# A grid of scratch fp32r matmul sequences over operand offsets, run once between the first FFN and the mixer of layer 0

A Trainium2 kernel in Tile, reviewed for correctness before it was run.

## The reference

~~~python
import math
import jax, jax.numpy as jnp
from jax import lax
import numpy as np
D_MODEL = 1024
BATCH = 1
SEQ = 256
DEPTH = 2
MEM_LEN = 256
N_MEM_HEADS = 4
MEM_HEAD_DIM = D_MODEL // N_MEM_HEADS
D_FF = 2816
MIX_WIDTH = D_MODEL
GROUP_WIDTH = MIX_WIDTH // 4
MLSTM_HEADS = 4
MLSTM_HEAD_DIM = GROUP_WIDTH // MLSTM_HEADS
MLSTM_CHUNK = 64
CONV_WIDTH = 4
POOL_GROUPS = 4
POOL_WINDOWS = (2, 4, 8, 16)
POOL_GROUP_DIM = GROUP_WIDTH // POOL_GROUPS
DIL_HEADS = 4
DIL_HEAD_DIM = GROUP_WIDTH // DIL_HEADS
DIL_PATTERNS = ((128, 1), (512, 4), (2048, 16))
DIFF_HEADS = 4
DIFF_HEAD_DIM = GROUP_WIDTH // DIFF_HEADS
DIFF_QK_HALF = DIFF_HEAD_DIM // 2
ATTN_BLOCK = 128
T5_BUCKETS = 32
T5_MAX_DIST = 2048
N_BIAS_HEADS = DIL_HEADS + DIFF_HEADS
IN_WIDTHS = (GROUP_WIDTH, GROUP_WIDTH, GROUP_WIDTH, GROUP_WIDTH, MLSTM_HEADS, MLSTM_HEADS,
             GROUP_WIDTH,
             GROUP_WIDTH, GROUP_WIDTH, GROUP_WIDTH,
             GROUP_WIDTH, GROUP_WIDTH, GROUP_WIDTH)
IN_WIDTH = sum(IN_WIDTHS)
RMS_EPS = 1e-6
SUBLN_EPS = 1e-5
kernel_name = "hybrid_parallel_groups_mlstm_pool_dilated_diff"
def _rms_norm(x, g, eps=RMS_EPS):
    xf = x.astype(jnp.float32)
    y = xf * lax.rsqrt(jnp.mean(xf * xf, axis=-1, keepdims=True) + eps)
    return (y * g.astype(jnp.float32)).astype(x.dtype)
def _swiglu(u, w_gate, w_up, w_down):
    return (jax.nn.silu(u @ w_gate) * (u @ w_up)) @ w_down
def _split_cols(z, widths):
    out, off = [], 0
    for w in widths:
        out.append(z[..., off:off + w])
        off += w
    return out
def _t5_bucket(dist):
    max_exact = T5_BUCKETS // 2
    d = jnp.maximum(dist, 1).astype(jnp.float32)
    large = max_exact + (jnp.log(d / max_exact) / math.log(T5_MAX_DIST / max_exact)
                         * (T5_BUCKETS - max_exact)).astype(jnp.int32)
    large = jnp.minimum(large, T5_BUCKETS - 1)
    return jnp.where(dist < max_exact, dist, large)
def _causal_conv(u, w, b):
    K, S = w.shape[0], u.shape[1]
    up = jnp.pad(u, ((0, 0), (K - 1, 0), (0, 0)))
    out = b
    for j in range(K):
        out = out + up[:, j:j + S] * w[j]
    return out
def _mlstm(q, k, v, o, ig, fg, conv_w, conv_b, gate_b, norm_g):
    B, S, _ = q.shape
    H, dh, L = MLSTM_HEADS, MLSTM_HEAD_DIM, MLSTM_CHUNK
    f32 = jnp.float32
    qk = jax.nn.silu(_causal_conv(jnp.concatenate([q, k], axis=-1), conv_w, conv_b))
    q, k = qk[..., :GROUP_WIDTH], qk[..., GROUP_WIDTH:]
    nc = S // L
    def to_chunks(t):
        return t.astype(f32).reshape(B, nc, L, H, dh).transpose(1, 0, 3, 2, 4)
    def gate_chunks(t):
        return t.reshape(B, nc, L, H).transpose(1, 0, 3, 2)
    qc, kc, vc = to_chunks(q), to_chunks(k) * (dh ** -0.5), to_chunks(v)
    gb = gate_b.astype(f32)
    igc = gate_chunks(ig.astype(f32) + gb[:H])
    lfc = gate_chunks(jax.nn.log_sigmoid(fg.astype(f32) + gb[H:]))
    causal = jnp.tril(jnp.ones((L, L), dtype=bool))
    def step(carry, xs):
        C, n, m = carry
        qq, kk, vv, ii, lf = xs
        b = jnp.cumsum(lf, axis=-1)
        dmat = b[..., :, None] - b[..., None, :] + ii[..., None, :]
        dmat = jnp.where(causal, dmat, -jnp.inf)
        inter_log = b + m[..., None]
        m_t = jnp.maximum(inter_log, jnp.max(dmat, axis=-1))
        inter_w = jnp.exp(inter_log - m_t)
        sc = jnp.einsum('bhtd,bhsd->bhts', qq, kk) * jnp.exp(dmat - m_t[..., None])
        num = inter_w[..., None] * jnp.einsum('bhtd,bhde->bhte', qq, C) \
            + jnp.einsum('bhts,bhse->bhte', sc, vv)
        den = inter_w * jnp.einsum('bhtd,bhd->bht', qq, n) + jnp.sum(sc, axis=-1)
        hh = num / jnp.maximum(jnp.abs(den), jnp.exp(-m_t))[..., None]
        b_last = b[..., -1]
        m_new = m_t[..., -1]
        w_s = jnp.exp(b_last[..., None] - b + ii - m_new[..., None])
        carry_w = jnp.exp(b_last + m - m_new)
        C_new = carry_w[..., None, None] * C + jnp.einsum('bhs,bhsd,bhse->bhde', w_s, kk, vv)
        n_new = carry_w[..., None] * n + jnp.einsum('bhs,bhsd->bhd', w_s, kk)
        return (C_new, n_new, m_new), hh
    init = (jnp.zeros((B, H, dh, dh), f32), jnp.zeros((B, H, dh), f32), jnp.zeros((B, H), f32))
    _, hc = lax.scan(step, init, (qc, kc, vc, igc, lfc))
    hs = hc.transpose(1, 0, 3, 2, 4).reshape(B, S, H, dh)
    mu = jnp.mean(hs, axis=-1, keepdims=True)
    var = jnp.mean(jnp.square(hs - mu), axis=-1, keepdims=True)
    hn = (hs - mu) * lax.rsqrt(var + RMS_EPS) * norm_g.astype(f32).reshape(H, dh)
    y = hn.reshape(B, S, H * dh) * jax.nn.sigmoid(o.astype(f32))
    return y.astype(o.dtype)
def _multiscale_pool(u, w_grp, scale):
    B, S, _ = u.shape
    G, c = POOL_GROUPS, POOL_GROUP_DIM
    f32 = jnp.float32
    ug = u.astype(f32).reshape(B, S, G, c)
    cs = jnp.pad(jnp.cumsum(ug, axis=1), ((0, 0), (1, 0), (0, 0), (0, 0)))
    t = jnp.arange(S)[:, None]
    win = jnp.array(POOL_WINDOWS, dtype=jnp.int32)[None, :]
    lo = jnp.maximum(t + 1 - win, 0)
    g = jnp.arange(G)[None, :]
    total = cs[:, 1:] - cs[:, lo, g]
    mean = total / jnp.minimum(t + 1, win).astype(f32)[None, :, :, None]
    y = jnp.einsum('bsgc,gcd->bsgd', mean - ug, w_grp.astype(f32))
    return (y.reshape(B, S, G * c) * scale.astype(f32)).astype(u.dtype)
def _dilated_branch(q, k, v, bias, dil, n_back):
    B, S, H, dh = q.shape
    f32 = jnp.float32
    L = S // dil
    blk = n_back
    nb = -(-L // blk)
    Lp = nb * blk
    def to_blocks(t):
        t = t.reshape(B, L, dil, H, dh).transpose(0, 2, 3, 1, 4)
        t = jnp.pad(t, ((0, 0), (0, 0), (0, 0), (0, Lp - L), (0, 0)))
        return t.reshape(B, dil, H, nb, blk, dh)
    def with_prev(t):
        prev = jnp.pad(t, ((0, 0), (0, 0), (0, 0), (1, 0), (0, 0), (0, 0)))[:, :, :, :nb]
        return jnp.concatenate([prev, t], axis=4)
    qb = to_blocks(q)
    kb = with_prev(to_blocks(k))
    vb = with_prev(to_blocks(v)).astype(f32)
    s = jnp.einsum('brhnqc,brhnkc->brhnqk', qb, kb).astype(f32) * (dh ** -0.5)
    qi = jnp.arange(blk)[:, None]
    kj = jnp.arange(2 * blk)[None, :]
    delta = qi + blk - kj
    key_idx = jnp.arange(nb)[:, None, None] * blk - blk + kj[None]
    valid = ((delta >= 0) & (delta <= n_back))[None] & (key_idx >= 0)
    s = s + bias[:, jnp.clip(delta, 0, n_back)][None, None, :, None]
    s = jnp.where(valid[None, None, None], s, -jnp.inf)
    m = jnp.max(s, axis=-1, keepdims=True)
    p = jnp.exp(s - m)
    l = jnp.sum(p, axis=-1)
    o = jnp.einsum('brhnqk,brhnkc->brhnqc', p, vb) / l[..., None]
    lse = m[..., 0] + jnp.log(l)
    o = o.reshape(B, dil, H, Lp, dh)[:, :, :, :L].transpose(0, 3, 1, 2, 4).reshape(B, S, H, dh)
    lse = lse.reshape(B, dil, H, Lp)[:, :, :, :L].transpose(0, 3, 1, 2).reshape(B, S, H)
    return o, lse
def _dilated_attention(q, k, v, dil_biases):
    B, S, H, dh = q.shape
    outs, lses = [], []
    for (w, d), b in zip(DIL_PATTERNS, dil_biases):
        o, lse = _dilated_branch(q, k, v, b, d, w // d)
        outs.append(o)
        lses.append(lse)
    wts = jax.nn.softmax(jnp.stack(lses), axis=0)
    o = jnp.sum(wts[..., None] * jnp.stack(outs), axis=0)
    return o.reshape(B, S, H * dh).astype(q.dtype)
def _diff_attention(q, k, v, lam_vecs, subln_g, bias_by_dist, lam_init):
    B, S, H, dv = q.shape
    dk = DIFF_QK_HALF
    f32 = jnp.float32
    scale = dk ** -0.5
    lv = lam_vecs.astype(f32)
    lam = jnp.exp(jnp.sum(lv[0] * lv[1])) - jnp.exp(jnp.sum(lv[2] * lv[3])) + lam_init
    kh = k.transpose(0, 2, 1, 3)
    k1, k2 = kh[..., :dk], kh[..., dk:]
    vh = v.transpose(0, 2, 1, 3).astype(f32)
    nq = S // ATTN_BLOCK
    qb = q.transpose(0, 2, 1, 3).reshape(B, H, nq, ATTN_BLOCK, 2 * dk).transpose(2, 0, 1, 3, 4)
    key_pos = jnp.arange(S)
    def block(args):
        qblk, start = args
        dist = start + jnp.arange(ATTN_BLOCK)[:, None] - key_pos[None, :]
        causal = dist >= 0
        bias = bias_by_dist[:, jnp.clip(dist, 0, S - 1)]
        def attn_map(qq, kk):
            s = jnp.einsum('bhqd,bhkd->bhqk', qq, kk).astype(f32) * scale + bias
            return jax.nn.softmax(jnp.where(causal, s, -jnp.inf), axis=-1)
        a = attn_map(qblk[..., :dk], k1) - lam * attn_map(qblk[..., dk:], k2)
        return jnp.einsum('bhqk,bhkd->bhqd', a, vh)
    o = lax.map(block, (qb, jnp.arange(nq) * ATTN_BLOCK))
    o = o.transpose(1, 0, 3, 2, 4).reshape(B, S, H, dv)
    o = o * lax.rsqrt(jnp.mean(o * o, axis=-1, keepdims=True) + SUBLN_EPS) * subln_g.astype(f32)
    o = o * (1.0 - lam_init)
    return o.reshape(B, S, H * dv).astype(q.dtype)
def _hybrid_mixer(u, w_in, w_out, conv_w, conv_b, gate_b, mlstm_g, pool_w, pool_scale,
                  dil_biases, lam_vecs, subln_g, diff_bias, lam_init):
    B, S, _ = u.shape
    z = u @ w_in
    qa, ka, va, oa, ia, fa, pb, qc, kc, vc, qd, kd, vd = _split_cols(z, IN_WIDTHS)
    ya = _mlstm(qa, ka, va, oa, ia, fa, conv_w, conv_b, gate_b, mlstm_g)
    yb = _multiscale_pool(pb, pool_w, pool_scale)
    yc = _dilated_attention(qc.reshape(B, S, DIL_HEADS, DIL_HEAD_DIM),
                            kc.reshape(B, S, DIL_HEADS, DIL_HEAD_DIM),
                            vc.reshape(B, S, DIL_HEADS, DIL_HEAD_DIM), dil_biases)
    yd = _diff_attention(qd.reshape(B, S, DIFF_HEADS, DIFF_HEAD_DIM),
                         kd.reshape(B, S, DIFF_HEADS, DIFF_HEAD_DIM),
                         vd.reshape(B, S, DIFF_HEADS, DIFF_HEAD_DIM),
                         lam_vecs, subln_g, diff_bias, lam_init)
    y = jnp.concatenate([ya, yb, yc, yd], axis=-1)
    return y @ w_out
def _cross_attention(u, mem_n, wq, wkv, wo):
    B, S, D = u.shape
    M = mem_n.shape[1]
    q = (u @ wq).reshape(B, S, N_MEM_HEADS, MEM_HEAD_DIM)
    kv = mem_n @ wkv
    k = kv[..., :D].reshape(B, M, N_MEM_HEADS, MEM_HEAD_DIM)
    v = kv[..., D:].reshape(B, M, N_MEM_HEADS, MEM_HEAD_DIM)
    s = jnp.einsum('bshd,bmhd->bhsm', q, k).astype(jnp.float32) * (MEM_HEAD_DIM ** -0.5)
    p = jax.nn.softmax(s, axis=-1)
    o = jnp.einsum('bhsm,bmhd->bshd', p, v.astype(jnp.float32)).astype(u.dtype)
    return o.reshape(B, S, D) @ wo
def setup_inputs(seed: int = 0) -> dict:
    key = jax.random.key(seed)
    keys = jax.random.split(key, 40)
    counter = [0]
    f32 = jnp.float32
    Lr, D, F = DEPTH, D_MODEL, D_FF
    def next_key():
        kk = keys[counter[0]]
        counter[0] += 1
        return kk
    def nrm(shape, scale):
        return jax.random.normal(next_key(), shape, f32) * scale
    def gain(shape):
        return 1.0 + 0.05 * jax.random.normal(next_key(), shape, f32)
    fgate_init = jnp.broadcast_to(jnp.linspace(3.0, 6.0, MLSTM_HEADS, dtype=f32), (Lr, MLSTM_HEADS))
    return {
        "x": nrm((BATCH, SEQ, D), 1.0),
        "mem": nrm((BATCH, MEM_LEN, D), 1.0),
        "t5_bias": nrm((T5_BUCKETS, N_BIAS_HEADS), 0.5),
        "ffn1_norm": gain((Lr, D)),
        "ffn1_w_gate": nrm((Lr, D, F), D ** -0.5),
        "ffn1_w_up": nrm((Lr, D, F), D ** -0.5),
        "ffn1_w_down": nrm((Lr, F, D), F ** -0.5),
        "mix_norm": gain((Lr, D)),
        "w_in": nrm((Lr, D, IN_WIDTH), D ** -0.5),
        "mlstm_conv_w": nrm((Lr, CONV_WIDTH, 2 * GROUP_WIDTH), CONV_WIDTH ** -0.5),
        "mlstm_conv_b": nrm((Lr, 2 * GROUP_WIDTH), 0.02),
        "mlstm_gate_b": jnp.concatenate([nrm((Lr, MLSTM_HEADS), 0.1),
                                         fgate_init + nrm((Lr, MLSTM_HEADS), 0.1)], axis=-1),
        "mlstm_norm": gain((Lr, GROUP_WIDTH)),
        "pool_w": nrm((Lr, POOL_GROUPS, POOL_GROUP_DIM, POOL_GROUP_DIM), POOL_GROUP_DIM ** -0.5),
        "pool_scale": gain((Lr, GROUP_WIDTH)),
        "diff_lambda": nrm((Lr, 4, DIFF_QK_HALF), 0.1),
        "diff_subln": gain((Lr, DIFF_HEAD_DIM)),
        "w_out": nrm((Lr, MIX_WIDTH, D), MIX_WIDTH ** -0.5),
        "xattn_norm": gain((Lr, D)),
        "mem_norm": gain((Lr, D)),
        "xattn_wq": nrm((Lr, D, D), D ** -0.5),
        "xattn_wkv": nrm((Lr, D, 2 * D), D ** -0.5),
        "xattn_wo": nrm((Lr, D, D), D ** -0.5),
        "ffn2_norm": gain((Lr, D)),
        "ffn2_w_gate": nrm((Lr, D, F), D ** -0.5),
        "ffn2_w_up": nrm((Lr, D, F), D ** -0.5),
        "ffn2_w_down": nrm((Lr, F, D), F ** -0.5),
        "final_norm": gain((D,)),
    }
def reference(x, mem, t5_bias, ffn1_norm, ffn1_w_gate, ffn1_w_up, ffn1_w_down, mix_norm, w_in,
              mlstm_conv_w, mlstm_conv_b, mlstm_gate_b, mlstm_norm, pool_w, pool_scale,
              diff_lambda, diff_subln, w_out, xattn_norm, mem_norm, xattn_wq, xattn_wkv, xattn_wo,
              ffn2_norm, ffn2_w_gate, ffn2_w_up, ffn2_w_down, final_norm):
    S = x.shape[1]
    dil_biases = [t5_bias[_t5_bucket(jnp.arange(w // d + 1) * d), :DIL_HEADS].T
                  for (w, d) in DIL_PATTERNS]
    diff_bias = t5_bias[_t5_bucket(jnp.arange(S)), DIL_HEADS:].T
    h = x
    for l in range(DEPTH):
        lam_init = 0.8 - 0.6 * math.exp(-0.3 * l)
        h = h + 0.5 * _swiglu(_rms_norm(h, ffn1_norm[l]), ffn1_w_gate[l], ffn1_w_up[l], ffn1_w_down[l])
        h = h + _hybrid_mixer(_rms_norm(h, mix_norm[l]), w_in[l], w_out[l],
                              mlstm_conv_w[l], mlstm_conv_b[l], mlstm_gate_b[l], mlstm_norm[l],
                              pool_w[l], pool_scale[l], dil_biases,
                              diff_lambda[l], diff_subln[l], diff_bias, lam_init)
        h = h + _cross_attention(_rms_norm(h, xattn_norm[l]), _rms_norm(mem, mem_norm[l]),
                                 xattn_wq[l], xattn_wkv[l], xattn_wo[l])
        h = h + 0.5 * _swiglu(_rms_norm(h, ffn2_norm[l]), ffn2_w_gate[l], ffn2_w_up[l], ffn2_w_down[l])
    return _rms_norm(h, final_norm)
_drawn_inputs = setup_inputs
def setup_inputs(seed=0):
    import zlib
    import numpy as np
    out = dict(_drawn_inputs(seed))
    spreads = {}
    factors = {'mlstm_conv_b': 7.697,
     'mlstm_norm': 3.524,
     'xattn_norm': 8.0,
     'mem_norm': 6.288,
     'ffn2_norm': 3.642}
    for name, (base, spread) in spreads.items():
        noise = np.random.default_rng([zlib.crc32(name.encode()), seed]).standard_normal(out[name].shape)
        drawn = base * np.exp(spread * noise) if base else spread * noise
        out[name] = __import__('jax').numpy.asarray(drawn.astype(out[name].dtype))
    for name, factor in factors.items():
        out[name] = (out[name] * factor).astype(out[name].dtype)
    return out
~~~

## The kernel before

This version passed the check below.

Parts that the change does not touch are left out, as marked.

~~~python
import math
from contextlib import ExitStack
import numpy as np
import concourse.bass as bass
import concourse.tile as tile
from concourse import mybir
from concourse._compat import with_exitstack
F32 = mybir.dt.float32
F32R = mybir.dt.float32r
BF16 = mybir.dt.bfloat16
AF = mybir.ActivationFunctionType
ALU = mybir.AluOpType
AX = mybir.AxisListType
L = 2
T = 256
D = 1024
KD = D // 128
FF = 2816
NG = FF // 256
KF = FF // 128
GW = 256
PAD_X, PAD_W = 48, 32
EPS = 1e-6
SUB_EPS = 1e-5
NEG = -1e30
SLAB = 1040
SPLIT = 2176
PLACES = {"pair": (1048, 8), "triple": (1080, 24), "moving": (1080, 56), "wide": (1096, 56)}
Z_OFF = {"qa": 0, "ka": 256, "va": 512, "oa": 768, "ia": 1024, "fa": 1028, "pb": 1032,
         "qc": 1288, "kc": 1544, "vc": 1800, "qd": 2056, "kd": 2312, "vd": 2568}
Z_ORDER = ["qa", "ka", "va+ia", "oa+fa", "qd", "kd", "vd", "qc", "kc", "vc", "pb"]
KV_EARLY = ["K0", "K1", "K2", "K3", "V0", "V1", "V2"]
KV_LATE = ["V3"]
OUT_ORDER = [0, 1, 2, 3, 6, 7, 4, 5]
MIX_ORDER = """qa  ka  va+ia cq  oa+fa ck gates  qd  kd rows  vd cols  qc ms0 mem  kc ds0  vc mp0 mp1 ds1  pb ms2 df0
    K0 mp2 mp3 dp0 df1 mout  K1 ds2 dp1  K2 mgain df2  K3 pool ds3 mback  V0 df3 dp2 cs0  V1 dp3 dout cf0 cf1 pout
    V2 dgain cs2""".split()
OUT_HOOKS = {0: ("cp0", "dback"), 1: ("cf2", "cf3"), 2: ("cp2",), 3: ("cout",)}
C_PER_LAYER = 66
C_FFN1, C_MIX, C_XATT, C_MEM, C_FFN2, C_CONVW, C_CONVB, C_MLN, C_POOL, C_SUB = \
    0, 8, 16, 24, 32, 40, 56, 60, 62, 64
C_FINAL = L * C_PER_LAYER
N_CHAN = C_FINAL + 8
def slab_plan():
    plan = []
    for l in range(L):
        for f in ("ffn1", "ffn2"):
            if f == "ffn2":
                plan += [("z:" + u, l, i, 1024) for i in range(2) for u in Z_ORDER[:2]]
                plan += [("z:" + u, l, i, 1040 if "+" in u else 1024) for u in Z_ORDER[2:] for i in range(2)]
                plan += [("kv:" + u, l, i, 1024) for u in KV_EARLY for i in range(2)]
                plan += [("w_out", l, k, 1024) for k in range(KD)]
                plan += [("kv:" + u, l, i, 1024) for u in KV_LATE for i in range(2)]
                plan += [("wq:%d" % hd, l, i, 1024) for i in range(2) for hd in range(2)]
                plan += [("wq:%d" % hd, l, i, 1024) for hd in range(2, 4) for i in range(2)]
                plan += [("wo", l, k, 1024) for k in range(KD)]
            plan += [(f + ":%s:0" % a, l, i, 1024) for i in range(2) for a in "gu"]
            plan += [(f + ":%s:%d" % (a, g), l, i, 1024) for g in range(1, NG) for a in "gu" for i in range(2)]
            plan += [(f + ":dn", l, i, 1024) for i in range(NG * 2)]
    return plan
def kind(u, l, i):
    if "+" in u:
        return "wide"
    if u in ("z:vd", "z:vc") or u.startswith("kv:V"):
        return "moving"
    if u[:2] in ("z:", "kv") or u in ("w_out", "wo") or (u == "ffn2:dn" and l == L - 1 and i >= NG * 3 // 2):
        return "triple"
    return "pair"
def fold(w):
    k, n = w.shape
    return w.reshape(k // 128, 128, n).transpose(1, 0, 2)
def lay_out(inp):
    a = {n: np.asarray(v) for n, v in inp.items()}
    f = np.float32
    parts = []
    cache = {}
    def once(key, fn):
        if key not in cache:
            cache[key] = fn()
        return cache[key]
    def part(u, l, i):
        if u.startswith("ffn"):
            name, kind = u.split(":")[:2]
            if kind in "gu":
                g = int(u.split(":")[2])
                w = once((name, kind, l), lambda: fold(a[name + ("_w_gate" if kind == "g" else "_w_up")][l]))
                return w[:, 4 * i:4 * i + 4, g * 256:g * 256 + 256]
            wd = once((name, "d", l), lambda: np.ascontiguousarray(
                fold(a[name + "_w_down"][l]).reshape(128, KF, 4, 256).transpose(0, 2, 1, 3)).reshape(128, KF * 4, 256))
            return wd[:, 4 * i:4 * i + 4]
        if u.startswith("z:"):
            w = once(("z", l), lambda: fold(a["w_in"][l]))
            cols = [w[:, 4 * i:4 * i + 4, Z_OFF[n]:Z_OFF[n] + (4 if n in ("ia", "fa") else 256)]
                    for n in u[2:].split("+")]
            return np.concatenate(cols, axis=2)
        if u.startswith("kv:"):
            w = once(("kv", l), lambda: fold(a["xattn_wkv"][l]))
            c = int(u[4]) * 256 + (D if u[3] == "V" else 0)
            return w[:, 4 * i:4 * i + 4, c:c + 256]
        if u.startswith("wq:"):
            w = once(("wq", l), lambda: fold(a["xattn_wq"][l]))
            c = int(u[3:]) * 256
            return w[:, 4 * i:4 * i + 4, c:c + 256]
        w = once((u, l), lambda: fold(a[{"w_out": "w_out", "wo": "xattn_wo"}[u]][l]))
        i = OUT_ORDER[i] if u == "w_out" else i
        return w[:, i:i + 1]
    plan = slab_plan()
    wall = np.empty(128 * sum(p[3] for p in plan), f)
    o = 0
    for u, l, i, n in plan:
        wall[o:o + 128 * n] = part(u, l, i).reshape(-1)
        o += 128 * n
    chan = np.zeros((128, N_CHAN), f)
    def col(c, v):
        v = v.reshape(-1, 128).T
        chan[:, c:c + v.shape[1]] = v
    for l in range(L):
        b = l * C_PER_LAYER
        col(b + C_FFN1, a["ffn1_norm"][l])
        col(b + C_MIX, a["mix_norm"][l])
        col(b + C_XATT, a["xattn_norm"][l])
        col(b + C_MEM, a["mem_norm"][l])
        col(b + C_FFN2, a["ffn2_norm"][l])
        for j in range(4):
            col(b + C_CONVW + 4 * j, a["mlstm_conv_w"][l][j])
        col(b + C_CONVB, a["mlstm_conv_b"][l])
        col(b + C_MLN, a["mlstm_norm"][l])
        col(b + C_POOL, a["pool_scale"][l])
        col(b + C_SUB, np.concatenate([a["diff_subln"][l]] * 2))
    col(C_FINAL, a["final_norm"])
    poolw = np.zeros((128, L, 2, 128), f)
    for l in range(L):
        for g in range(4):
            r = slice((g % 2) * 64, (g % 2) * 64 + 64)
            poolw[r, l, g // 2, r] = a["pool_w"][l, g]
    def tok(v):
        return np.ascontiguousarray(fold(np.ascontiguousarray(v[0].T))).reshape(128, KD * T)
    t = np.arange(T)
# ... lines 139 to 165 left out
class Weights:
    def __init__(self, tc, ctx, wall, nraw, nhl, ahead):
# ... lines 168 to 174 left out
        self.raw_p = ctx.enter_context(tc.tile_pool(name="wraw", bufs=nraw))
        self.hl_p = ctx.enter_context(tc.tile_pool(name="whl", bufs=nhl))
# ... lines 177 to 180 left out
    def load(self, mid=None):
# ... lines 182 to 184 left out
        r = self.raw_p.tile([128, SLAB], F32, name="raw", tag="raw")
# ... lines 186 to 193 left out
    def split(self, mid=None):
# ... lines 195 to 200 left out
        t = self.hl_p.tile([128, SPLIT], F32R, name="whl", tag="whl")
# ... lines 202 to 224 left out
def trunk(ctx: ExitStack, tc: tile.TileContext, xT, memT, wall, chan, gateb, dlam, t5, poolw, c128, small, out):
    nc = tc.nc
    V, S, G, PE = nc.vector, nc.scalar, nc.gpsimd, nc.tensor
    const = ctx.enter_context(tc.tile_pool(name="const", bufs=1))
    res = ctx.enter_context(tc.tile_pool(name="res", bufs=1))
    big = ctx.enter_context(tc.tile_pool(name="big", bufs=8))
    zp = ctx.enter_context(tc.tile_pool(name="zp", bufs=13))
    at = ctx.enter_context(tc.tile_pool(name="at", bufs=2))
    sm = ctx.enter_context(tc.tile_pool(name="sm", bufs=2))
    pp = ctx.enter_context(tc.tile_pool(name="pp", bufs=2, space=bass.MemoryType.PSUM))
    ps = ctx.enter_context(tc.tile_pool(name="ps", bufs=4, space=bass.MemoryType.PSUM))
    dr = ctx.enter_context(tc.tile_pool(name="dr", bufs=1, space=bass.MemoryType.DRAM))
    W = Weights(tc, ctx, wall, 4, 5, 4)
    def pproj():
        return pp.tile([128, 1024], F32, name="pj", tag="pj")
    def psmall():
        return ps.tile([128, 512], F32, name="pq", tag="pq")
    def ztile(name, dt=F32):
        return zp.tile([128, 542], dt, name=name, tag="z")
    def pair(ap):
        return ap.rearrange("p (a b) -> p a b", a=2)
    warm = zp.tile([128, 1084], BF16, name="warm", tag="z")
    G.memset(warm[:, 0:512], 0.0)
    hall = res.tile([128, KD + KD * T], F32, name="h")
    h = hall[:, KD:].rearrange("p (k t) -> p k t", k=KD)
    ch = const.tile([128, N_CHAN], F32, name="ch")
# ... lines 251 to 262 left out
    cc = const.tile([128, 896], F32, name="cc")
    ident = cc[:, 0:128]
    nu0 = cc[:, 128:384]
    invc = cc[:, 384:896].rearrange("p (a b) -> p a b", a=2)
    ones = const.tile([128, 1], F32, name="ones")
    G.memset(ones[:], 1.0)
    onesr = const.tile([128, 1], F32R, name="onesr")
    V.tensor_copy(out=onesr[:], in_=ones[:])
    epsc = const.tile([128, 1], F32, name="epsc")
    G.memset(epsc[:], EPS)
    nhalf = const.tile([128, 8], F32, name="nhalf")
    G.memset(nhalf[:], -0.5)
    va = const.tile([128, 2, 4, 65], F32, name="va")
    G.memset(va[:, :, :, 64:65], 1.0)
    prod4 = const.tile([128, 64 + PAD_X], F32, name="prod4")
    xs = res.tile([128, KD, 2, T], F32R, name="xs")
# ... lines 279 to 283 left out
    def after(b, a):
        tc.add_manual_dep(b.ins, a.ins.name,
# ... lines 286 to 288 left out
    class Norm:
# ... lines 290 to 306 left out
        def row(self):
            v = psmall()
            w = ones
            if not self.quick:
                a, b = self.rows
                two = ztile("sr", F32R)
                V.tensor_tensor(out=a, in0=a, in1=b, op=ALU.add)
                S.copy(out=two[:, 0:256], in_=a)
                V.tensor_tensor(out=two[:, 256:512], in0=a, in1=two[:, 0:256].bitcast(F32), op=ALU.subtract)
                self.rows, w = [two[:, 0:256], two[:, 256:512]], onesr
            n = len(self.rows)
            for i, row in enumerate(self.rows):
                PE.matmul(v[:, 0:256], w[:, 0:1].to_broadcast([128, 128]), row, start=(i == 0), stop=(i == n - 1))
            r = sm.tile([128, T], F32, name="rb", tag="rb")
# ... lines 321 to 327 left out
        def rstd(self):
            rows = self.rows
            if not self.quick:
                V.tensor_tensor(out=rows[0], in0=rows[0], in1=rows[1], op=ALU.add)
                rows = rows[:1]
            v = psmall()
            n = len(rows)
            for i, row in enumerate(rows):
                for b in range(2):
                    PE.matmul(v[:, b:b + 1], row[:, b * 128:b * 128 + 128], ones[:, 0:1],
                              start=(b == 0 and i == 0), stop=(b == 1 and i == n - 1), skip_group_check=True)
            r = sm.tile([128, 2], F32, name="r_tok", tag="r_tok")
            m = sm.tile([128, 2], F32, name="ms", tag="ms")
# ... lines 341 to 343 left out
    def row_bcast(r, copy=True):
        b = psmall()
        for i in range(2):
            PE.matmul(b[:, i * 128:i * 128 + 128], r[:, i:i + 1].to_broadcast([128, 128]), ident,
                      start=(i == 0), stop=(i == 1), skip_group_check=True)
        if not copy:
            return b
        rb = sm.tile([128, T], F32, name="rb", tag="rb")
# ... lines 352 to 355 left out
    def mm3(o, w, x, first, last):
        PE.matmul(o, w(0), x[:, 0, :], start=first, stop=False, skip_group_check=True)
        PE.matmul(o, w(0), x[:, 1, :], start=False, stop=False, skip_group_check=True)
        PE.matmul(o, w(1), x[:, 0, :], start=False, stop=last, skip_group_check=True)
    def mm2(o, w, x, first, last):
        PE.matmul(o.rearrange("p (s t) -> p s t", s=2), w(0), x, start=first, stop=False, skip_group_check=True)
        PE.matmul(o[:, 0:256], w(1), x[:, 0, :], start=False, stop=last, skip_group_check=True)
    def join(p, n0=0, n=2):
        v = p[:, n0 * 512:(n0 + n) * 512].rearrange("p (a s t) -> p a s t", a=n, s=2)
# ... lines 365 to 398 left out
    def proj_M(u, l, x, width):
# ... lines 400 to 402 left out
        for i in range(2):
            w = W.get(u, l, i, width)
            for kk in range(4):
                k = 4 * i + kk
                for b in range(2):
                    c = slice(b * 128, b * 128 + 128)
                    for n, (i_, j_) in enumerate(((0, 0), (0, 1), (1, 0))):
                        PE.matmul(o[b], x(k)[:, i_, c], w[j_][:, kk, :], start=(k == 0 and n == 0 and (b == 0 or step == 512)),
                                  stop=(k == KD - 1 and n == 2 and (b == 1 or step == 512)), skip_group_check=True)
            flush()
        return p if width == 256 else o
    xk = lambda k: xs[:, k, :, :]
    def split_pair(j, c):
        for k in (2 * j, 2 * j + 1):
            split_rows(h[:, k, :], c, k, xs[:, k, 0, :], xs[:, k, 1, :])
    def new_rows(j, c, norm):
        if c is not None:
# ... lines 420 to 425 left out
    for j in range(4):
        row = lambda k: split_rows(h[:, k, :], None, k, xs[:, k, 0, :], xs[:, k, 1, :])
        row(2 * j)
        W.split(lambda: row(2 * j + 1))
    for j in range(4):
        norm.add(h[:, 2 * j:2 * j + 2, :])
    for _ in range(3):
        W.load()
    nc.sync.dma_start(out=cc[:], in_=c128[:, 0:896])
    gained = {}
    def final_gain(k):
# ... lines 437 to 440 left out
    def ffn(l, name, norm, c_next, extra=()):
        fs, rbs = [], []
        first = l == 0 and name == "ffn1"
        def finish(g, gate, up):
# ... lines 445 to 448 left out
            if g == 0:
                rb05 = sm.tile([128, T + PAD_W], F32, name="rb05", tag="rb05", bufs=1)
                S.activation(out=rb05[:, 0:T], in_=rbs[0][:], func=AF.Copy, scale=0.5)
                rbs.append(rb05[:, 0:T])
            V.tensor_tensor(out=up[:, 0:512], in0=gate[:, 0:512], in1=up[:, 0:512], op=ALU.mult)
            tag = ("y", "m", "kv")[min(g // 4, 2)]
            f = big.tile([128, 1024], F32R, name="fs", tag=tag, bufs=7 if tag == "kv" else 4)
            S.copy(out=part(f, 0), in_=pair(up[:, 0:512]))
# ... lines 457 to 518 left out
    def out_proj(u, l, y, order, c_next, hooks=()):
        two = [pproj() for _ in range(2)]
        banks = [two[j % 2][:, (j // 2) * 512:(j // 2) * 512 + 512] for j in range(4)]
        slabs = []
        nxt = Norm()
# ... lines 524 to 543 left out
    memd = dr.tile([128, KD * T], F32, name="memd")
    def mem_tile(j, src):
        m = big.tile([128, 512], F32, name="mem", tag="kv", bufs=7)
# ... lines 547 to 561 left out
    sel = const.tile([64, 4], F32R, name="sel")
    mhl = const.tile([64, 384], F32R, name="mhl")
    G.memset(mhl.bitcast(F32)[:], 0.0)
    pw = const.tile([128, L, 2, 128], F32, name="pw")
    gb = const.tile([128, L, 8], F32, name="gb")
    t5s = const.tile([32, 8], F32, name="t5s")
    bt = const.tile([128, 8, 256], F32, name="bt")
    maskb = const.tile([128, 128], BF16, name="maskb")
    identb = const.tile([128, 128], BF16, name="identb")
    nlam = const.tile([128, L], F32, name="nlam")
    subg = const.tile([128, L], F32, name="subg")
    def tables():
# ... lines 574 to 583 left out
        selt = sm.tile([64, 4], F32, name="selt", tag="selt", bufs=1)
# ... lines 585 to 589 left out
        with tc.issue_after(keep["start"].ins):
            V.tensor_copy(out=sel[:], in_=selt[:])
        pb = psmall()
        PE.matmul(pb[0:8, :], t5s[:], hot[0:32, 0:512], start=True, stop=True)
        rows = ztile("rows")
        V.tensor_tensor(out=rows[0:8, 0:512], in0=pb[0:8, :], in1=crt[0:8, 0:512], op=ALU.add)
        drow = dr.tile([8, 512], F32, name="drow")
        ld(out=drow[:], in_=rows[0:8, 0:512])
        keep["drow"] = drow
        V.tensor_copy(out=maskb[:], in_=maskf[:, 0:128])
        V.tensor_copy(out=identb[:], in_=ident)
        with tc.issue_after(keep["start"].ins):
            lambdas(dl)
# ... lines 603 to 618 left out
    def flip_rows():
        anti = ztile("anti", F32R)[:, 0:128]
        V.tensor_copy(out=anti, in_=antif)
        for i in range(4):
            bh, bl = keep["bhl%d" % i]
            pf = psmall()
            PE.matmul(pf[:], anti, bh[:, 0:512], start=True, stop=False)
            PE.matmul(pf[:], anti, bl[:, 0:512], start=False, stop=True)
            S.copy(out=bt[:, 2 * i:2 * i + 2, :], in_=pair(pf[:]))
    def lambdas(dl):
        for l in range(L):
# ... lines 630 to 633 left out
            e = sm.tile([128, 2], F32, name="le", tag="le")
            V.tensor_reduce(out=e[:], in_=pr, axis=AX.X, op=ALU.add)
            ee = sm.tile([128, 2], F32, name="lee", tag="lee")
# ... lines 637 to 641 left out
    def mixer(l, norm, c_next):
        cb = l * C_PER_LAYER
        R = []
# ... lines 645 to 649 left out
        def yk(k):
            if k // 2 not in ys:
                ys[k // 2] = big.tile([128, 1024], F32R, name="ys", tag="y", bufs=4)
# ... lines 653 to 657 left out
        def back(t, k0, gains):
            p = psmall()
            for c in range(2):
                for b in range(2):
                    PE.transpose(p[:, c * 256 + b * 128:c * 256 + b * 128 + 128],
                                 t[:, b * 256 + c * 128:b * 256 + c * 128 + 128], ident)
            for c in range(2):
                y_out(p[:, c * 256:c * 256 + 256], k0 + c, gains(c))
        z = {}
        def stack(u, t):
# ... lines 668 to 670 left out
            two = [big.tile([128, 1024], F32R, name=u + "s", tag="y", bufs=4) for _ in range(2)]
            z[u] = [two[g // 2][:, (g % 2) * 512:(g % 2) * 512 + 512] for g in range(4)]
            for g in range(4):
                for i, src in enumerate((hi, lo, hi) if u == "qd" else (hi, hi, lo)):
                    nc.sync.dma_start(out=z[u][g][32 * i:32 * i + 32, :].bitcast(F32), in_=src.bitcast(F32)[32 * g:32 * g + 32, 0:512])
        def emit(u):
# ... lines 677 to 724 left out
            elif u == "va+ia":
                o = proj_M("z:" + u, l, xk, 260)
                r = rstd()[0]
                ig = sm.tile([128, 2, 4], F32, name="ig", tag="ig")
# ... lines 729 to 734 left out
            else:
# ... lines 736 to 738 left out
                fg = sm.tile([128, 2, 4], F32, name="fg", tag="fg")
                rh = sm.tile([128, 2], F32, name="rh", tag="rh")
# ... lines 741 to 749 left out
        def group_rms(src, eps, f=1.0):
            sq = ztile("gsq")
            S.activation(out=sq[:, 0:512], in_=src, func=AF.Square)
            va_ = sm.tile([128, 8], F32, name="gv", tag="gv")
            V.tensor_reduce(out=va_[:], in_=sq[:, 0:512].rearrange("p (a b) -> p a b", a=8), axis=AX.X, op=ALU.add)
            V.tensor_scalar(out=va_[:], in0=va_[:], scalar1=f / 64, scalar2=f * eps, op0=ALU.mult, op1=ALU.add)
            rs = sm.tile([128, 8], F32, name="gr", tag="gr")
# ... lines 757 to 771 left out
        def mlstm_gates():
            fg, ig = z["fg"], z["ig"]
            na = sm.tile([128, 8], F32, name="na", tag="na")
# ... lines 775 to 778 left out
            tc.add_manual_dep(e.ins, pre.ins.name, mybir.DependencyInfo(mybir.DependencyClass.NoSync, mybir.DependencyReason.DATA),
                              reason="table set")
            S.activation(out=na[:], in_=na[:], func=AF.Ln, bias=ones[:, 0:1])
            lf = sm.tile([128, 2, 4], F32, name="lf", tag="lf")
            V.scalar_tensor_tensor(out=lf[:].rearrange("p a b -> p (a b)"), in0=fgf, scalar=0.0, in1=na[:], op0=ALU.min,
                                   op1=ALU.subtract)
            z["lf"] = lf
        def mlstm_rows():
            lf, ig = z["lf"], z["ig"]
            pa = psmall()
            PE.matmul(pa[0:4, 0:256], lf[:, 0, :], nu0, start=True, stop=False, skip_group_check=True)
            PE.matmul(pa[0:4, 0:128], ig[:, 0, :], ident, start=False, stop=False, skip_group_check=True)
            PE.matmul(pa[0:4, 128:256], ig[:, 1, :], ident, start=False, stop=False, skip_group_check=True)
            PE.matmul(pa[0:4, 128:256], lf[:, 1, :], nu0[:, 0:128], start=False, stop=True, skip_group_check=True)
            ar = sm.tile([4, 256], F32, name="ar", tag="ar", bufs=1)
            V.tensor_copy(out=ar[:], in_=pa[0:4, 0:256])
            mr = sm.tile([4, 256], F32, name="mrow", tag="mrow", bufs=1)
# ... lines 796 to 800 left out
        def mlstm_cols():
            ar, mr, ig = z["ar"], z["mr"], z["ig"]
            pt = psmall()
            for i, src in enumerate((ar[:, 0:128], ar[:, 128:256], mr[:, 0:128], mr[:, 128:256])):
                PE.matmul(pt[:, 4 * i:4 * i + 4], src, ident[0:4, 0:4], start=(i == 0), stop=(i == 3), skip_group_check=True)
            am = sm.tile([128, 16], F32, name="am", tag="am")
            V.tensor_copy(out=am[:], in_=pt[:, 0:16])
            et = sm.tile([128, 8], F32, name="et", tag="et")
# ... lines 809 to 812 left out
        def mlstm_scores(hd):
            qs, ks, am = z["qs"], z["ks"], z["am"]
            c0 = (hd // 2) * 256
            two = (hd, hd + 1)
            wts = []
            for i in two:
                pw_ = psmall()
                PE.matmul(pw_[:, 0:384], sel[:, i:i + 1].to_broadcast([64, 128]), mhl[:], start=True, stop=False,
                          skip_group_check=True)
                PE.matmul(pw_[:].rearrange("p (a b) -> p a b", a=2)[:, :, 0:128], identb[:],
                          maskb[:].unsqueeze(1).to_broadcast([128, 2, 128]), start=False, stop=True, skip_group_check=True)
                wt = at.tile([128, 384], F32, name="wt", tag="att")
                S.activation(out=wt[:, 0:256], in_=pw_[:, 0:256], func=AF.Exp, bias=am[:, i:i + 1])
                S.activation(out=wt[:, 256:384], in_=pw_[:, 256:384], func=AF.Exp, bias=am[:, 4 + i:5 + i])
                wts.append(wt)
            ps2 = [psmall() for _ in two]
            half = [slice(0, 64), slice(64, 128)]
            for p, r in zip(ps2, half):
                PE.matmul(p[:, 0:256], ks[r, c0:c0 + 128], qs[r, c0:c0 + 256], start=True, stop=False, skip_group_check=True)
            for p, r in zip(ps2, half):
                PE.matmul(p[:, 256:384], ks[r, c0 + 128:c0 + 256], qs[r, c0 + 128:c0 + 256], start=False, stop=True,
                          skip_group_check=True)
            for i, p, wt in zip(two, ps2, wts):
                sc = at.tile([128, 384], F32, name="sc", tag="sc", bufs=3)
                V.scalar_tensor_tensor(out=sc[:], in0=p[:, 0:384], scalar=0.125, in1=wt[:], op0=ALU.mult, op1=ALU.mult)
                z["sc%d" % i] = sc
        def mlstm_pv(hd):
            va, sc = z["va"], z["sc%d" % hd]
            if hd == 0:
                z["pn"] = [psmall(), pproj()[:, 0:512]]
            pn = z["pn"]
            o = slice(hd * 65, hd * 65 + 65)
            PE.matmul(pn[0][:, o], sc[:, 0:128], va[:, 0, hd, :], start=(hd == 0), stop=(hd == 3), skip_group_check=True)
            PE.matmul(pn[1][:, o], sc[:, 128:256], va[:, 0, hd, :], start=(hd == 0), stop=False, skip_group_check=True)
            PE.matmul(pn[1][:, o], sc[:, 256:384], va[:, 1, hd, :], start=False, stop=(hd == 3), skip_group_check=True)
        def mlstm_out():
            pn, et = z["pn"], z["et"]
            hh = ztile("hh")
            den = sm.tile([128, 2, 4], F32, name="den", tag="den")
# ... lines 852 to 861 left out
            mu = sm.tile([128, 8], F32, name="mu", tag="mu")
# ... lines 863 to 873 left out
        def scores(maps):
            ps_ = [psmall() for _ in maps]
            for (qt, kt, rows, c0, head, name), p in zip(maps, ps_):
                PE.matmul(p[:, 0:128], qt[rows, c0:c0 + 128], kt[rows, c0:c0 + 128], start=True, stop=False, skip_group_check=True)
            for (qt, kt, rows, c0, head, name), p in zip(maps, ps_):
                PE.matmul(p[:, 128:384], qt[rows, c0 + 128:c0 + 256], kt[rows, c0:c0 + 256], start=False, stop=True,
                          skip_group_check=True)
            ret = []
            for (qt, kt, rows, c0, head, name), p in zip(maps, ps_):
                s = at.tile([128, 384], F32, name="att", tag="att")
                nm = sm.tile([128, 2], F32, name="nm", tag="nm", bufs=4)
                e = at.tile([128, 384], F32, name=name, tag=name, bufs=2 if name == "e1" else 1)
                ll = sm.tile([128, 2], F32, name="ll", tag="ll", bufs=4)
# ... lines 887 to 893 left out
        def flip(e):
            p = psmall()
            for i in range(3):
                PE.transpose(p[:, i * 128:i * 128 + 128], e[:, i * 128:i * 128 + 128], ident)
            t = at.tile([128, 384], F32, name="sc", tag="sc", bufs=3)
            S.copy(out=t[:], in_=p[:, 0:384])
            return t
        def diff_scores(hd):
            qd, kd = z["qd"], z["kd"]
            if hd == 0:
                z["rl"] = sm.tile([128, 4, 2], F32, name="rl", tag="rl")
# ... lines 905 to 908 left out
            cf = sm.tile([128, 2], F32, name="cf", tag="cf")
# ... lines 910 to 919 left out
        def diff_pv(hd):
            vd, t = z["vd"], z["t%d" % hd]
            if hd == 0:
                z["po"] = psmall()
            po = z["po"]
            vs = lambda b: vd[:, b * 256 + hd * 64:b * 256 + hd * 64 + 64]
            o = hd * 64
            PE.matmul(po[:, o:o + 64], t[:, 0:128], vs(0), start=(hd == 0), stop=False, skip_group_check=True)
            PE.matmul(po[:, 256 + o:320 + o], t[:, 128:256], vs(0), start=False, stop=False, skip_group_check=True)
            PE.matmul(po[:, 256 + o:320 + o], t[:, 256:384], vs(1), start=False, stop=(hd == 3), skip_group_check=True)
        def diff_out():
            po, rl = z["po"], z["rl"]
# ... lines 932 to 944 left out
        def dil_scores(hd):
            qc, kc = z["qc"], z["kc"]
            c0 = (hd // 2) * 256
            two = scores([(qc, kc, slice(64 * i, 64 * i + 64), c0, hd + i, "e1") for i in range(2)])
            for i, (e, ll) in enumerate(two):
                V.reciprocal(out=ll[:], in_=ll[:])
                V.tensor_scalar(out=e[:, 0:128], in0=e[:, 0:128], scalar1=ll[:, 0:1], scalar2=None, op0=ALU.mult)
# ... lines 952 to 955 left out
        def dil_pv(hd):
            vc = z["vc"]
            if hd == 0:
                z["po2"] = psmall()
            po2 = z["po2"]
            c0 = (hd // 2) * 256
            vs = lambda b, i: vc[:, b * 256 + (hd + i) * 64:b * 256 + (hd + i) * 64 + 64]
            for i in range(2):
                PE.matmul(po2[64 * i:64 * i + 64, c0:c0 + 256], vs(0, i), z["t%d" % (hd + i)][:, 0:256], start=(hd == 0), stop=False,
                          skip_group_check=True)
            for i in range(2):
                PE.matmul(po2[64 * i:64 * i + 64, c0 + 128:c0 + 256], vs(1, i), z["t%d" % (hd + i)][:, 256:384], start=False,
                          stop=(hd == 2), skip_group_check=True)
        def dil_out():
            for c in range(2):
# ... lines 971 to 990 left out
        def pool_out():
            dd = z["dd"]
            pq = psmall()
            for c in range(2):
                PE.matmul(pq[:, c * 256:c * 256 + 256], pw[:, l, c, :], dd[:, c * 256:c * 256 + 256], start=(c == 0),
                          stop=(c == 1), skip_group_check=True)
            for c in range(2):
                y_out(pq[:, c * 256:c * 256 + 256], 2 + c, gcol(cb + C_POOL, c))
        ms = []
        mk = lambda k: hl(ms[k // 2], k % 2)
        def mem_rows():
            for j in range(4):
                m = mem_tile(j, memd)
                ms.append(big.tile([128, 1024], F32R, name="ms", tag="m", bufs=4))
                for a in range(2):
                    x = mk(2 * j + a)
                    split_rows(m[:, a * 256:a * 256 + 256], cb + C_MEM, 2 * j + a, x[:, 0, :], x[:, 1, :])
        kv = {}
        def kv_unit(u):
            def ev(_, p):
                last = u == KV_LATE[-1]
                t = big.tile([128, 1024], F32R, name=u, tag="m" if last else "kv", bufs=4 if last else 7)
                kv[u] = t
                halves(p, t)
            if u[0] == "K":
                proj_T(["kv:" + u], l, mk, ev, whole=True)
            else:
                ev(u, proj_M("kv:" + u, l, mk, 256))
        steps = {"cq": lambda: mlstm_conv("qa", 0, "qs"), "ck": lambda: mlstm_conv("ka", 1, "ks"), "gates": mlstm_gates, "rows": mlstm_rows, "cols": mlstm_cols, "mout": mlstm_out, "mgain": mlstm_gain, "dgain": diff_gain,
                 "mback": mlstm_back, "dout": diff_out, "dback": diff_back, "cout": dil_out, "pool": pool, "pout": pool_out,
                 "mem": mem_rows}
        for i in range(4):
            for n, f in (("ms", mlstm_scores), ("mp", mlstm_pv), ("ds", diff_scores), ("df", diff_flip), ("dp", diff_pv),
                         ("cs", dil_scores), ("cf", dil_flip), ("cp", dil_pv)):
                steps[n + str(i)] = lambda i=i, f=f: f(i)
        for st in MIX_ORDER:
            if st in steps:
                steps[st]()
            elif st[0] in "KV":
                kv_unit(st)
            else:
                emit(st)
        nxt = out_proj("w_out", l, yk, OUT_ORDER, c_next, {i: [steps[n] for n in v] for i, v in OUT_HOOKS.items()})
        for u_ in KV_LATE:
            kv_unit(u_)
        return nxt, kv
    def cross(l, norm, kv, c_next):
        R = []
        os_ = [big.tile([128, 1024], F32R, name="os", tag="y", bufs=4) for _ in range(4)]
        ok = lambda k: hl(os_[k // 2], k % 2)
        st = {}
        def wq(hd):
            hds = (0, 1) if hd == 0 else (hd,)
            for i in hds:
                st["q", i] = big.tile([128, 1024], F32R, name="xq", tag="m", bufs=4)
            if hd == 0:
                def scale():
                    r = norm.rstd()
                    r16 = sm.tile([128, 2], F32, name="r16", tag="r16")
                    V.tensor_scalar(out=r16[:], in0=r[:], scalar1=1.0 / 16, scalar2=None, op0=ALU.mult)
                    R.append(r16)
                later.extend([lambda: None] * 2)
                later.append(scale)
            proj_T(["wq:%d" % i for i in hds], l, xk, lambda u, p: halves(p, st["q", int(u[3:])]))
        def scores(hd):
            qt, kt = st["q", hd], kv["K%d" % hd]
            p = psmall()
            for b in range(2):
                for d in range(2):
                    mm3(p[:, b * 256:b * 256 + 256], lambda i: hl(qt, d)[:, i, b * 128:b * 128 + 128], hl(kt, d),
                          b == 0 and d == 0, b == 1 and d == 1)
            nm = sm.tile([128, 2], F32, name="nm", tag="nm", bufs=4)
            V.tensor_reduce(out=nm[:], in_=pair(p[:]), axis=AX.X, op=ALU.max, negate=True)
            V.tensor_tensor(out=nm[:], in0=nm[:], in1=R[0][:], op=ALU.mult)
            e = ztile("xe")
            ll = sm.tile([128, 2], F32, name="ll", tag="ll", bufs=4)
            for b in range(2):
                S.activation(out=e[:, b * 256:b * 256 + 256], in_=p[:, b * 256:b * 256 + 256], func=AF.Exp, bias=nm[:, b:b + 1],
                             scale=R[0][:, b:b + 1], accum_out=ll[:, b:b + 1])
            V.reciprocal(out=ll[:], in_=ll[:])
            for b in range(2):
                V.tensor_scalar(out=e[:, b * 256:b * 256 + 256], in0=e[:, b * 256:b * 256 + 256], scalar1=ll[:, b:b + 1],
                                scalar2=None, op0=ALU.mult)
            st["e", hd] = e
        def flip(hd):
            e = st["e", hd]
            p = psmall()
            for b in range(2):
                for m in range(2):
                    PE.transpose(p[:, m * 256 + b * 128:m * 256 + b * 128 + 128],
                                 e[:, b * 256 + m * 128:b * 256 + m * 128 + 128], ident)
            t = big.tile([128, 1024], F32R, name="xt", tag="m", bufs=4)
            halves(p, t)
            st["t", hd] = t
        def pv(hd):
            t, vt = st["t", hd], kv["V%d" % hd]
            p = psmall()
            for d in range(2):
                for m in range(2):
                    mm3(p[:, d * 256:d * 256 + 256], lambda i: hl(vt, m)[:, i, d * 128:d * 128 + 128], hl(t, m),
                          d == 0 and m == 0, d == 1 and m == 1)
            halves(p, os_[hd])
        wq(0)
        scores(0)
        wq(2)
        scores(1)
        flip(0)
        wq(3)
        scores(2)
        flip(1)
        pv(0)
        hooks = {0: (lambda: scores(3), lambda: flip(2), lambda: pv(1)), 2: (lambda: flip(3), lambda: pv(2)), 4: (lambda: pv(3),)}
        return out_proj("wo", l, ok, list(range(KD)), c_next, hooks)
    for l in range(L):
        cb = l * C_PER_LAYER
        norm = ffn(l, "ffn1", norm, cb + C_MIX, {1: (tables,), 3: (toeplitz,), 4: (mem_norm,), 6: (split_bias,), 7: (flip_rows,)} if l == 0 else ())
        norm, kv = mixer(l, norm, cb + C_XATT)
        norm = cross(l, norm, kv, cb + C_FFN2)
        norm = ffn(l, "ffn2", norm, None if l == L - 1 else cb + C_PER_LAYER + C_FFN1)
    pr = norm.row()
    for i, (k, n) in enumerate(((0, 1), (1, 1), (2, 2), (4, 2), (6, 2))):
        o = gained[k // 2][:, (k % 2) * 256:(k % 2 + n) * 256].rearrange("p (a b) -> p a b", a=n)
        V.tensor_tensor(out=o, in0=o, in1=pr[:, 0:256].unsqueeze(1).to_broadcast([128, n, T]), op=ALU.mult)
        (nc.sync, nc.scalar)[i % 2].dma_start(out=out[:, 256 * k:256 * (k + n)].rearrange("p (a b) -> p a b", a=n), in_=o)
_INS = ["xT", "memT", "wall", "chan", "gateb", "dlam", "t5", "poolw", "c128", "small"]
def kernel(**inputs):
    import concourse.bacc as _bacc
    import concourse.tile as _tile
    from concourse.bass_utils import run_bass_kernel_spmd as _run
    nc = _bacc.Bacc("TRN2", target_bir_lowering=False, num_devices=1)
    laid = lay_out(inputs)
    arrays, args = {}, []
    for name in _INS:
        a = np.ascontiguousarray(laid[name])
        arrays[f"in_{name}_dram"] = a
        args.append(nc.dram_tensor(f"in_{name}_dram", a.shape, mybir.dt.from_np(a.dtype), kind="ExternalInput").ap())
    args.append(nc.dram_tensor("out_0_dram", (128, KD * T), F32, kind="ExternalOutput").ap())
    with _tile.TileContext(nc) as tc:
        trunk(tc, *args)
    r = _run(nc, [arrays], core_ids=[0])
    got = np.asarray(r.results[0]["out_0_dram"]).reshape(128, KD, T)
    return np.ascontiguousarray(got.transpose(2, 1, 0)).reshape(1, T, D)
~~~

## The change

The change adds `grid_of_places`, which runs the kernel's three matmul patterns (`two`, `three`, `move`) with the weight operand at every pair of 64-byte steps within a 512-byte window. Each combination is preceded by one of five kinds of other TensorE work, and a further list `KICKS` alternates a fixed placement with chosen ones. Operands are fp32r copies of the current `xs` rows, and results go to two scratch PSUM tiles that are copied out at the end. The grid is called once after `ffn1` of layer 0, and the model's own result is meant to stay the same.

~~~diff
--- before.py
+++ after.py
@@ -24,8 +24,9 @@
 SUB_EPS = 1e-5
 NEG = -1e30
 SLAB = 1040
 SPLIT = 2176
+KICKS = [(64, r) for r in range(64, 512, 64)] + [(0, 0), (32, 0), (96, 0), (128, 0), (64, 32), (64, 480), (128, 192), (0, 64), (128, 448)]
 PLACES = {"pair": (1048, 8), "triple": (1080, 24), "moving": (1080, 56), "wide": (1096, 56)}
 Z_OFF = {"qa": 0, "ka": 256, "va": 512, "oa": 768, "ia": 1024, "fa": 1028, "pb": 1032,
          "qc": 1288, "kc": 1544, "vc": 1800, "qd": 2056, "kd": 2312, "vd": 2568}
 Z_ORDER = ["qa", "ka", "va+ia", "oa+fa", "qd", "kd", "vd", "qc", "kc", "vc", "pb"]
@@ -1100,11 +1101,66 @@
         flip(1)
         pv(0)
         hooks = {0: (lambda: scores(3), lambda: flip(2), lambda: pv(1)), 2: (lambda: flip(3), lambda: pv(2)), 4: (lambda: pv(3),)}
         return out_proj("wo", l, ok, list(range(KD)), c_next, hooks)
+    def grid_of_places():
+        f4 = ztile("f4")
+        V.tensor_copy(out=f4[:, 0:512], in_=xs[:, 0, :, :].bitcast(F32).rearrange("p s t -> p (s t)"))
+        r4 = big.tile([128, 1024], F32R, name="r4", tag="kv", bufs=7)
+        w4 = big.tile([128, 1024], F32R, name="w4", tag="kv", bufs=7)
+        for t in (r4, w4):
+            for c in range(2):
+                V.tensor_copy(out=t[:, c * 512:c * 512 + 512], in_=f4[:, 0:512])
+        a, q = psmall(), psmall()
+        def wp(i, place, n):
+            o = 512 * i + place // 4
+            return w4[:, o:o + n]
+        xa, x0, x1 = r4[:, 0:512], r4[:, 0:256], r4[:, 256:512]
+        mm = lambda n, w, x: PE.matmul(a[:, 0:n], w, x, start=True, stop=True, skip_group_check=True)
+        def interrupt(n):
+            if n in (0, 4):
+                for b in range(2):
+                    PE.matmul(q[:, b:b + 1], cc[:, b * 128:b * 128 + 128], ones[:, 0:1], start=True, stop=True, skip_group_check=True)
+            if n in (1, 4):
+                for b in range(3):
+                    PE.transpose(q[:, 0:128], cc[:, 128 * b:128 * b + 128], ident)
+            if n == 2:
+                for b in range(3):
+                    PE.matmul(q[:, 0:64], w4[:, 128 * b:128 * b + 128], r4[:, 0:64], start=True, stop=True, skip_group_check=True)
+            if n == 3:
+                PE.matmul(q[:, 0:128], identb[:], maskb[:], start=True, stop=True, skip_group_check=True)
+        def two(p, r):
+            mm(512, wp(0, p, 128), xa)
+            mm(256, wp(1, r, 128), x0)
+        def three(p, r):
+            mm(256, wp(0, p, 128), x0)
+            mm(256, wp(0, p, 128), x1)
+            mm(256, wp(1, r, 128), x0)
+        def move(p, r):
+            mm(256, x0[:, 0:128], wp(0, p, 256))
+            mm(256, x0[:, 0:128], wp(1, r, 256))
+            mm(256, x1[:, 0:128], wp(0, p, 256))
+        places = range(0, 512, 64)
+        for f, reps in ((two, 4), (three, 3), (move, 3)):
+            for p in places:
+                for r in places:
+                    for n in range(5):
+                        interrupt(n)
+                        for i in range(reps):
+                            f(p, r)
+        for k in KICKS:
+            for n in range(5):
+                interrupt(n)
+                for g in range(5):
+                    for i in range((4, 2)[g % 2]):
+                        two(*((64, 0), k)[g % 2])
+        V.tensor_copy(out=f4[:, 0:512], in_=a[:])
+        V.tensor_copy(out=f4[:, 0:512], in_=q[:])
     for l in range(L):
         cb = l * C_PER_LAYER
         norm = ffn(l, "ffn1", norm, cb + C_MIX, {1: (tables,), 3: (toeplitz,), 4: (mem_norm,), 6: (split_bias,), 7: (flip_rows,)} if l == 0 else ())
+        if l == 0:
+            grid_of_places()
         norm, kv = mixer(l, norm, cb + C_XATT)
         norm = cross(l, norm, kv, cb + C_FFN2)
         norm = ffn(l, "ffn2", norm, None if l == L - 1 else cb + C_PER_LAYER + C_FFN1)
     pr = norm.row()
~~~

## The check

The check is the build for the chip, then a run in the instruction-level simulator with its race detector on. The run must end, and the outputs must be finite and agree with the reference within bounds. The ways it can end:

A. it passes
B. a data race: two accesses to the same memory (SBUF, PSUM or DRAM) that nothing orders, a PSUM bank conflict among them
C. a semaphore race: a wait that different increments can meet, or an increment or clear that is not ordered with a wait and can change what the wait sees
D. deadlock or hang: instructions wait on each other for ever, whether the build finds the cycle, the simulator stops, or the run times out
E. NaN or inf turns up in an output or on the way
F. wrong values: finite, but they differ from the reference by more than the check allows
G. a read of memory that was never written or still holds another tile's data, or an access out of bounds
H. the build refuses the kernel: no space, an operand or instruction that the hardware rules do not allow, or a check of the builder such as low-precision accumulation
I. the chip stops the program with an error

## The review, before the run

**Effect on the model's data.** The grid reads `xs[:, 0, :, :]`, `cc`, `ones`, `identb` and `maskb`. It writes only its own tiles `f4`, `r4`, `w4`, `a` and `q`. Nothing later reads those, so the output values cannot change. F is unlikely.

**Inputs written in time.** `cc` is filled by the `nc.sync.dma_start(out=cc[:], ...)` at the start. `identb` and `maskb` are written in `tables`, which runs as hook 1 of the same `ffn1`. `xs` has been written since the start and is split again by that FFN. `r4` and `w4` are filled over all 1024 columns by the two-trip copy loop. Safe.

**Indices.** `wp` reaches at most 512 + 448/4 + 256 = 880 of 1024 columns in `move`. In `KICKS`, 512 + 480/4 + 128 = 760. The `cc` slices end at 384 of 896. Safe.

**Dtypes.** The fp32r operands come from `V.tensor_copy` into F32R tiles, as `anti` and `onesr` do. The `cc` matmuls are F32 with F32, and the mask matmul is bf16 with bf16. The transposes go from F32 to F32. Outputs are at most 512 fp32, one bank. Safe.

**Slots.** `r4` and `w4` take two of the seven `kv` slots. The last FFN groups (8 to 10) hold three of them, and the mixer's `mem`, K and V tiles come later. `f4` is one of thirteen `z` slots. `a` and `q` hold two of the four `ps` slots until the closing copies. Nothing in the grid waits for a mixer tile, so no cycle appears. No pool grows.

**Ordering.** All writes to `a` and `q` are TensorE instructions in program order. The VectorE copies come after them through Tile's tracked dependencies. The later writes to `f4` are ordered through Tile's tracked dependencies too. No race is visible.

**Instruction count.** `two` gives 64·5·4·2 = 2560 matmuls, and `three` and `move` give 2880 each. `KICKS` gives 16·5·16·2 = 2560. The interrupts give 208·14 = 2912. That is about 13,800 more TensorE instructions, which is heavy but finite.

**PSUM contents at the final reads.** This part deserves the least trust.

For `a`, `two` writes `a[:, 0:512]` and then `a[:, 0:256]`, both with `start=True`. Columns 256 to 511 end with cleared written-bits but hold data that this tile wrote. The Trainium skill's PSUM page says a first matmul clears bits and not data. The passing kernel already packs several transposes into one bank and reads them all. Reading `a[:]` should be fine.

For `q`, every write comes from `interrupt`:
- n = 0 and 4: `q[:, b:b + 1]` for b = 0, 1, so columns 0 and 1.
- n = 1 and 4: `PE.transpose(q[:, 0:128], ...)`.
- n = 2: `q[:, 0:64]`.
- n = 3: `q[:, 0:128]`.

The union over all trips is columns 0 to 127. The last line is `V.tensor_copy(out=f4[:, 0:512], in_=q[:])`, and `psmall()` makes `q` 512 columns wide. So 384 of the 512 columns are read without `q` ever having written them.

The `ps` pool has four slots, reused throughout `ffn1`. Those bytes therefore still belong to an earlier `psmall` tile, or were never written and are NaN. `start=True` does not help, because it clears bits and leaves the data of untouched columns. That the result is unused does not help either, since the read itself is what the simulator refuses. The old code slices such reads to what was written, for example `in_=p[:, 0:384]` in `flip`. Reading `q[:, 0:128]` would close this.

If the stale read were tolerated, the rest would pass. If the columns were fresh NaN, the complaint could take the form of E.

Chances: A 11%, B 1%, C 1%, D 2%, E 3%, F 1%, G 78%, H 3%, I 0%.

Forecast: G

## The result

The version read memory that it had not written, or went out of bounds.

~~~text
RuntimeError: Attempt to read data for psum tensor pq_1929 (id: 38) accessed memory that's potentially conflicting with
  - pq_1097 (line 242, id: 23)
~~~

## The repair

A later version passed the same check. Against the failing version:

~~~diff
--- before.py
+++ after.py
@@ -1148,19 +1148,19 @@
                         for i in range(reps):
                             f(p, r)
         for k in KICKS:
             for n in range(5):
                 interrupt(n)
                 for g in range(5):
                     for i in range((4, 2)[g % 2]):
                         two(*((64, 0), k)[g % 2])
         V.tensor_copy(out=f4[:, 0:512], in_=a[:])
-        V.tensor_copy(out=f4[:, 0:512], in_=q[:])
+        V.tensor_copy(out=f4[:, 0:128], in_=q[:, 0:128])
     for l in range(L):
         cb = l * C_PER_LAYER
         norm = ffn(l, "ffn1", norm, cb + C_MIX, {1: (tables,), 3: (toeplitz,), 4: (mem_norm,), 6: (split_bias,), 7: (flip_rows,)} if l == 0 else ())
         if l == 0:
             grid_of_places()
         norm, kv = mixer(l, norm, cb + C_XATT)
         norm = cross(l, norm, kv, cb + C_FFN2)
         norm = ffn(l, "ffn2", norm, None if l == L - 1 else cb + C_PER_LAYER + C_FFN1)
     pr = norm.row()
~~~

## Why

**The fault.** `grid_of_places` takes its two PSUM tiles with `a, q = psmall(), psmall()`. `psmall` is `return ps.tile([128, 512], F32, name="pq", tag="pq")`, so each tile is 512 columns wide and shares the four slots of the `pq` tag with every other `psmall` tile of the kernel.

Only `interrupt` writes `q`. Its output slices are `q[:, b:b + 1]` for b = 0 and 1, `q[:, 0:128]` from the transposes, `q[:, 0:64]`, and `q[:, 0:128]` from the mask matmul. Over all 208 rounds of five calls, their union is columns 0 to 127. The last line then reads everything: `V.tensor_copy(out=f4[:, 0:512], in_=q[:])`. Columns 128 to 511, 384 in all, are read although `q` never wrote them.

**How the message comes about.** `q` sits in a slot that an earlier `pq` tile had used. Writing columns 0 to 127 makes only those bytes the property of the new tile. The rest still belong to the earlier one, and the simulator refuses the read: "Attempt to read data for psum tensor pq_1929" against "pq_1097 (line 242, id: 23)". With the one added `KICKS` line counted in, line 242 is the `return ps.tile(...)` line of `psmall`, so the older owner is another `psmall` tile.

`start=True` does not change this, because it clears written-bits and writes no data to columns the matmul does not output. The number of grid trips does not matter either, since every trip writes the same slices.

The message names both tiles `pq`, so by itself it does not say whether `a` or `q` was refused. The code does. The first matmul of `two` is `mm(512, wp(0, p, 128), xa)`, which writes all 512 columns of `a`, so `in_=a[:]` reads only the tile's own data. The repair agrees, because it leaves the copy of `a` as it was.

**The repair.** One line changes: `V.tensor_copy(out=f4[:, 0:128], in_=q[:, 0:128])`. The read now matches the union of the writes, so no foreign byte is touched. This cures the fault and does not merely silence the check. The output slice is narrowed with it, to keep the shapes equal. Columns 128 to 511 of `f4` then keep the values copied from `a`, and no later line reads `f4`.

The grid loops, `KICKS`, the `wp` offsets, the `kv` tiles `r4` and `w4`, and the call placed after `ffn1` are unchanged in the passing version. They had nothing to do with the failure.

**Not settled.** The evidence does not show which `psmall` call made `pq_1097`, which of the four slots it was, or what values the 384 columns held.

## On a chip

The result would probably not suffer on a chip, and here it is the checker that objects. The Trainium skill's PSUM page says that bytes a matmul does not write keep their old data and stay readable by VectorE, so the copy would put stale values into columns 128 to 511 of `f4`, and by the code nothing reads `f4` afterwards. No chip run is shown; the same over-wide read could give wrong numbers where the unwritten columns feed the output.

## The review in hindsight

The review was right, in both the letter and the line. The deciding step was to list every output slice in `interrupt` by its case n, take the union ("columns 0 to 127"), and set it against the 512 columns that `psmall()` gives and `in_=q[:]` reads. It listed the slices that `two` writes to `a` and cleared that tile for the right reason, namely that the 512-column matmul of `two` is among its writers. It also named the repair that was later made, a read of `q[:, 0:128]`.

It left open whether the columns were still an earlier tile's or never written. The message settles this: they conflicted with `pq_1097`, another `psmall` tile. The forecast letter covers both cases, though the review kept a small chance that fresh NaN would be reported as E.

## What to carry to other kernels

When scratch work is added with a shared PSUM helper that always returns a full bank, take the union of all slices written to the tile and compare it with the slice read at the end. A copy whose result nobody uses is still a read, and the simulator refuses it if any byte belongs to an earlier tile of the same tag. Do this for each tile separately: two tiles from the same helper, read by identical lines, can differ in what was written to them.
